# A change to a kernel

A Trainium2 kernel in Tile. Each change is traced through the code before it is run; then its result is given, and at the end why.

## The inputs

From the reference program:

~~~python
D_MODEL = 1024
BATCH = 1
SEQ = 256
DEPTH = 1
MIX_WIDTH = D_MODEL
HEAD_DIM = 64
SWA_Q_HEADS = 8
SWA_KV_HEADS = 2
SWA_GROUP = SWA_Q_HEADS // SWA_KV_HEADS
WINDOW = 128
BLOCK = 128
DIFF_HEADS = 4
DIFF_VDIM = 2 * HEAD_DIM
Q_BLOCK = 128
SWA_Q_COLS = SWA_Q_HEADS * HEAD_DIM
SWA_KV_COLS = SWA_KV_HEADS * HEAD_DIM
DIFF_QK_COLS = DIFF_HEADS * 2 * HEAD_DIM
DIFF_V_COLS = DIFF_HEADS * DIFF_VDIM
IN_COLS = SWA_Q_COLS + 2 * SWA_KV_COLS + 2 * DIFF_QK_COLS + DIFF_V_COLS
SWA_OUT = SWA_Q_HEADS * HEAD_DIM
DIFF_OUT = DIFF_HEADS * DIFF_VDIM
MEM_LEN = 256
CROSS_HEADS = 4
CROSS_HEAD_DIM = D_MODEL // CROSS_HEADS
D_FF = 4 * D_MODEL
ROPE_THETA = 10000.0
NORM_EPS = 1e-5
DEPTH_2 = 2
D_FF_2 = 2816
N_EVEN = (DEPTH_2 + 1) // 2
N_ODD = DEPTH_2 // 2
N_ADA = 9
EPS = 1e-6
NEG_INF = -1e30
CONV_WIDTH = 512
CONV_GROUPS = 8
CONV_TAPS = 3
MLA_HEADS = 8
MLA_NOPE = 64
MLA_ROPE = 32
MLA_V = 64
Q_LORA = 256
KV_LORA = 128
HY_IN = 3 * CONV_WIDTH + Q_LORA + KV_LORA + MLA_ROPE
def setup_inputs(seed=0):
    out = dict(first_inputs(seed))
    for name, value in second_inputs(seed + 1).items():
        if name != "x":
            out[name + "_2"] = value
    return out
def setup_inputs(seed=0):
    import zlib
    import numpy as np
    out = dict(_drawn_inputs(seed))
    spreads = {}
    factors = {'g_mix': 3.006,
     'sinks': 7.919,
     'lambda_q1': 3.711,
     'lambda_k2': 8.0,
     'g_diff': 4.324,
     'g_cross': 8.0,
     'g_mem': 8.0,
     'g_mlp': 3.185,
     'g_final': 2.747,
     'norm_g_2': 5.022,
     'final_g_2': 8.43,
     'hy_q_norm_2': 60.353,
     'hy_kv_norm_2': 64.0,
     'nsa_cmp_pe_2': 57.976,
     'nsa_gate_b_2': 64.0,
     'nsa_cmp_w1_2': 3.115}
    for name, (base, spread) in spreads.items():
        noise = np.random.default_rng([zlib.crc32(name.encode()), seed]).standard_normal(out[name].shape)
        drawn = base * np.exp(spread * noise) if base else spread * noise
        out[name] = __import__('jax').numpy.asarray(drawn.astype(out[name].dtype))
    for name, factor in factors.items():
        out[name] = (out[name] * factor).astype(out[name].dtype)
    return out
~~~

## The kernel

This version passes the check below. Parts that the changes do not touch are left out, as marked.

~~~python
import math
from collections import deque
from contextlib import ExitStack
import numpy as np
import concourse.bass as bass
import concourse.tile as tile
from concourse import mybir
import concourse._compat as _compat
def _warn_once_fixed(msg, *args, **kwargs):
    pass
_compat.warn_once_per_call_stack = _warn_once_fixed
_compat.log.warn_once_per_call_stack = _warn_once_fixed
F = mybir.dt.float32
R = mybir.dt.float32r
B16 = mybir.dt.bfloat16
I32 = mybir.dt.int32
AF = mybir.ActivationFunctionType
OP = mybir.AluOpType
AX = mybir.AxisListType
P = 128
S = 256
D = 1024
KD = D // P
DFF1 = 4096
DFF2 = 2816
NEG = -1e30
RAW_BUFS = 4
SPLIT_BUFS = 5
SPLIT_AHEAD = 3
LEAD = 1
HY = 14
NS = 9
ADA_LAGS = (0, 1, 3, 4)
ADA_GAP = 2
GP = 32
# ... lines 36 to 42 stand in the diff
ROOM = {"first": 0.35, "up": 0.75, "down": 1.2, "none": 0.0}
def _tiles(w):
    K, M = w.shape
    return w.reshape(K // P, P, M // P, P).transpose(0, 2, 1, 3)
def _units(seq):
    T, _, n = seq.shape
    per = 2048 // n
    assert T % per == 0
    u = seq.reshape(T // per, per, P, n).transpose(0, 2, 1, 3)
    return np.ascontiguousarray(u).reshape(T // per, P, per * n)
def pack_pairs(w):
    t = _tiles(w)
    K, M = t.shape[:2]
    t = t.reshape(K, M // 2, 2, P, P).transpose(1, 0, 2, 3, 4)
    return _units(t.reshape(-1, P, P))
def pack_cols(w):
    t = _tiles(w).transpose(1, 0, 2, 3)
    return _units(t.reshape(-1, P, P))
def early_order(K, M):
    kh, mh = K // 2, M // 2
    out = [(m, k) for m in range(mh) for k in range(kh)]
    for m in range(mh):
        out += [(m, k) for k in range(kh, K)] + [(m + mh, k) for k in range(K)]
    return out
def pack_early(w):
    t = _tiles(w)
    return _units(np.stack([t[k, m] for m, k in early_order(*t.shape[:2])]))
def pack_rows(w, kk):
    K, M = w.shape
    u = w.reshape(K // P // kk, kk, P, M).transpose(0, 2, 1, 3)
    return np.ascontiguousarray(u).reshape(K // P // kk, P, kk * M)
def pack_ada(w):
    t = w.reshape(4, 2, P, 9, D).transpose(3, 0, 2, 1, 4)
    return np.ascontiguousarray(t).reshape(36, P, 2048)
def cols(v):
    return np.ascontiguousarray(v.reshape(-1, P).T)
def layout(i):
    a = {}
    g = lambda n: np.asarray(i[n])
    a["xT"] = np.ascontiguousarray(g("x")[0].T.reshape(KD, P, S).transpose(1, 0, 2))
    a["memT"] = np.ascontiguousarray(g("mem")[0].T.reshape(KD, P, S).transpose(1, 0, 2))
    a["pos"] = np.ascontiguousarray(np.broadcast_to(
        np.stack([g("positions")[0], g("positions_2")[0]])[None], (P, 2, S)))
    w = g("w_in")[0]
    q = w[:, :512].reshape(D, 8, 64)
    qp = [np.concatenate([q[:, j], q[:, j + 4]], 1) for j in range(4)]
    wt = np.concatenate([w[:, 512:768]] + qp + [w[:, 768:1792]], 1)
    a["w_in"] = pack_pairs(wt)
    a["w_in_v"] = pack_rows(np.ascontiguousarray(w[:, 1792:]), 4)
    wo = g("w_out")[0]
    o = wo[:512].reshape(8, 64, D)
    rows = [o[h] for j in range(4) for h in (j, j + 4)]
    a["w_out"] = pack_early(np.concatenate(rows + [wo[512:]], 0))
    a["w_cq"] = pack_pairs(g("w_cq")[0])
    a["w_ck"] = pack_pairs(g("w_ckv")[0][:, :D])
    cv = g("w_ckv")[0][:, D:]
    a["w_cv"] = np.concatenate([pack_rows(np.ascontiguousarray(cv[:, h * 512:(h + 1) * 512]), 4)
                                for h in range(2)])
    a["w_co"] = pack_early(g("w_co")[0])
    a["w_up"] = pack_pairs(g("w_up")[0])
    a["w_down"] = pack_cols(g("w_down")[0])
    for l in range(2):
# ... lines 105 to 185 left out
        self.at, o = {}, 0
# ... lines 187 to 190 left out
COLP = Slices([("c", 8), ("g_mix", 8), ("g_cross", 8), ("g_mem", 8), ("g_mlp", 8), ("g_final", 8),
# ... lines 192 to 196 left out
class Step:
    def __init__(self, fn, unit=None, sub=None, raw=False, late=0, more=False):
        self.fn, self.unit, self.sub, self.raw, self.late, self.more = fn, unit, sub, raw, late, more
        self.quiet, self.lazy, self.room = False, 0, ROOM["first"]
# ... lines 201 to 239 left out
class Kernel:
    def __init__(self, tc, ctx, dram, out):
        self.tc, self.nc, self.dram, self.out = tc, tc.nc, dram, out
        pool = lambda n, b, **k: ctx.enter_context(tc.tile_pool(name=n, bufs=b, **k))
        self.const = pool("const", 1)
        self.work = pool("work", 2)
        self.gp = pool("gp", GP)
        self.rawp = pool("rawp", RAW_BUFS)
# ... lines 248 to 269 left out
    def w(self, name, shape, dt=F, tag=None, bufs=2):
        return self.work.tile(shape, dt, name=name, tag=tag or name, bufs=bufs)
    def t(self, name, shape=None, dt=F):
        return self.work.tile(shape or [P, S], dt, name=name, tag="t", bufs=9)
    def c(self, name, shape, dt=F):
        return self.const.tile(shape, dt, name=name, tag=name)
    def ps(self, name, shape, tag, bufs=2, dt=F):
        return self.psum.tile(shape, dt, name=name, tag=tag, bufs=bufs)
# ... lines 278 to 337 left out
        self.live, self.raws, self.next_dma = 0, {}, 0
# ... lines 339 to 346 left out
            t = self.rawp.tile([P, 2048], F, name="raw", tag="raw")
# ... lines 348 to 355 left out
    def pump(self, must, ahead=SPLIT_AHEAD):
# ... lines 357 to 409 left out
    def pairs(self, name, x, kc, evac, unit0=0, npairs=None, st=None, head=0, tags=("mm", "mm"),
# ... lines 411 to 414 left out
        def done(pr, ps, behind=True):
            if st is not None and "rbs" not in st:
                st.setdefault("wait", []).append(lambda: done(pr, ps))
            elif pr == head - 1 and behind:
                st["behind"] = lambda: done(pr, ps, False)
            elif pr < head:
                t = [self.g("un") for _ in range(2)]
                b = [self.w("unb", [P, 1], bufs=4) for _ in range(2)]
# ... lines 423 to 433 left out
        for s0 in range(0, total, sub_tiles):
            def fn(hi, lo, s0=s0):
                for t in range(s0, min(s0 + sub_tiles, total)):
# ... lines 437 to 441 left out
                    if pr < head:
# ... lines 443 to 463 left out
    def singles(self, name, x, kc, evac, early=False, tags=("mm", "mm", "S")):
        steps, state = [], {}
        order = early_order(kc, KD) if early else [(m, k) for m in range(KD) for k in range(kc)]
        for s0 in range(0, KD * kc, 8):
            def fn(hi, lo, s0=s0):
                for t in range(s0, s0 + 8):
                    m, k = order[t]
                    if k == 0:
                        if early and m < KD // 2:
# ... lines 473 to 478 left out
                    first = k == 0 and not (early and m < KD // 2 and m % 2)
                    w = (hi[:, o:o + P], lo[:, o:o + P])
                    if early:
                        self.mm3w(state[m], w, x(k)[:2], start=first, stop=k == kc - 1)
                    else:
                        self.mm2(state[m], w, x(k), start=first, stop=k == kc - 1)
# ... lines 485 to 510 left out
    def norm_part(self, st, c, n, xc, gain, dst=None):
        nc = self.nc
        i = st["i"] = st.get("i", -1) + 1
        if dst is not None:
# ... lines 515 to 518 left out
            if i == n - 1 or "first" in st:
                self.flush()
        if c in st.get("keep", ()):
# ... lines 522 to 524 left out
        for key in ("", "2") if gains else ("",):
# ... lines 526 to 528 left out
            elif st.get("first") and c % 2:
# ... lines 530 to 542 left out
        if i == max(0, min(5, n - 2)) and "first" not in st:
            self.table(AF.Sqrt)
    def norm_sum(self, st, width, eps, tag="O", table=None):
# ... lines 546 to 555 left out
        def inverse(src, e, name):
            sd = self.w("sd", [P, 2])
            self.act(sd, src, AF.Sqrt, scale=1.0 / width, bias=self.eps[e])
            rr = self.w(name, [P, 2], bufs=4)
            nc.vector.reciprocal(rr, sd)
            return rr
        rr = inverse(ps[:, 0:2], eps, "rr")
        if two:
            v = self.w("v2", [P, 2])
            nc.vector.tensor_mul(v, rr, rr)
            nc.vector.tensor_tensor(v, ps[:, 2:4], v, OP.mult)
            r2 = inverse(v, 1e-6, "rr2")
            nc.vector.tensor_mul(r2, r2, rr)
            st["by"] = r2
            st["by1"] = rr
        else:
            st["by"] = rr
            st["rr"] = rr
        if table is not None:
            self.table(table)
    def along(self, out, by):
        for tb in range(2):
            self.mm(out[:, tb * P:tb * P + P], by[:, tb:tb + 1].to_broadcast([P, P]), self.eye)
    def norm_bc(self, st, scale=1.0):
        rb = self.ps("rb", [P, S], "S")
        self.along(rb, st["by"])
        st["rbs"] = self.g("rbs") if st.get("own") else self.w("rbs", [P, S], bufs=1)
        self.act(st["rbs"], rb, scale=scale)
        for f in st.pop("wait", ()):
            f()
    def norm_apply(self, st, gain, shift, c0, c1):
        nc = self.nc
        last = None
        for c in range(c0, c1):
            t = self.t("nt")
            if ("xg", c) in st:
                nc.gpsimd.tensor_tensor(t, st.pop(("xg", c)), st["rbs"], OP.mult)
            else:
                nc.vector.scalar_tensor_tensor(t, self.x[:, c, :], gain(c), st["rbs"], op0=OP.mult, op1=OP.mult)
            hi, lo = self.h_part(c)[:2]
            sh = shift(c)
            self.act(hi, t, AF.Identity, bias=sh)
            if last:
                nc.vector.scalar_tensor_tensor(*last, op0=OP.add, op1=OP.subtract)
            last = (lo, t, sh, hi.bitcast(F))
        nc.vector.scalar_tensor_tensor(*last, op0=OP.add, op1=OP.subtract)
    def shift_cols(self, sh):
        hi, lo = self.h[:, :, 2 * S], self.h[:, :, 2 * S + 1]
        self.act(hi, sh)
        self.nc.vector.tensor_tensor(lo, sh, hi.bitcast(F), OP.subtract)
    def normed(self, st, gs, width=D, eps=1e-6, gain=None, shift=None, head=0, table=None, after=()):
        quiet = lambda xs: [setattr(x, "quiet", True) for x in xs]
        n1 = Step(lambda: self.norm_sum(st, width, eps, table=table))
        n2 = Step(lambda: self.norm_bc(st))
        if not head:
            quiet(gs[:2])
            return gs[:1] + [n1] + gs[1:2] + [n2] + gs[2:]
        def behind():
            self.pump(self.at, SPLIT_AHEAD + 1)
            st["behind"]()
            self.second()
        ap = [Step(lambda c=c: self.norm_apply(st, gain, lambda c: shift()[:, c:c + 1], c, c + 4)) for c in (0, 4)]
        e = 2 * head
        at = 2 if head == 2 else 3
        st["shift"] = shift
        if "two" not in st and head == 2:
            st["keep"] = range(KD)
        def times_gain():
            for c in range(KD):
                st["xg", c] = self.g("xg")
                self.nc.gpsimd.tensor_scalar(st["xg", c], self.x[:, c, :], gain(c), None, op0=OP.mult)
        out = gs[:1] + [n1] + ([Step(times_gain)] if head == 3 else []) + gs[1:at] + [n2] + gs[at:e - 1]
        out += [ap[0]] + gs[e - 1:e] + [ap[1], Step(behind)] + list(after) + gs[e:]
        quiet(gs[:e + 2])
        return out
    def h_dst(self):
        def dst(c):
            if c == 0:
                self.h = self.work.tile([P, KD, 2 * S + 2], R, name="h", tag="h", bufs=1)
            return self.h_part(c)
        return dst
    def h_part(self, c):
        return self.h[:, c, S:2 * S], self.h[:, c, :S], self.h[:, c, :2 * S], None
    def h_src(self):
        return self.h_part
    def room(self, kind, steps):
        for s in steps:
            s.room = ROOM[kind]
        return steps
    def ada_steps(self, l):
        nc = self.nc
        st = {}
        steps = []
        M = self.M[l]
        def piece(s, q, n):
            k = 2 * q + n
            def fn(raw):
                if k == 0:
                    st["acc", s] = self.w("adacc", [P, D], bufs=2)
                acc = st["acc", s]
                src = raw[:, n * D:(n + 1) * D]
                scale = self.sc[:, k:k + 1]
                if k == 0:
                    self.act(acc, src, scale=scale)
                else:
                    nc.vector.scalar_tensor_tensor(acc, src, scale, acc, op0=OP.mult, op1=OP.add)
            return Step(fn, (f"ada{l}", 4 * s + q), raw=True, more=n < 1)
        def rows(r):
            def fn():
                ps = self.ps("ada", [P, 512], "O")
                for s in (2 * r, 2 * r + 1):
                    for jh in range(2) if s < 9 else ():
                        g = (2 * s + jh) % 4
                        self.mm(ps[32 * g:32 * g + 32, :], self.Z, st["acc", s][:, jh * 512:(jh + 1) * 512])
                n = P if r < 4 else 64
                st["sb"] = [self.t("adasb"), self.t("adasb")]
                for b in range(2):
                    self.act(st["sb"][b][:n], ps[:n, b * S:(b + 1) * S])
            return fn
        def post(r):
            def fn():
                M.have.update((2 * r, 2 * r + 1))
                n = P if r < 4 else 64
                sb = st["sb"]
                tp = self.ps("adat", [P, 4, P], "O")
                for c in range(4):
                    nc.tensor.transpose(tp[:, c, :n], sb[c // 2][:n, c % 2 * P:c % 2 * P + P], self.eye[:n, :n])
                for s in (2 * r, 2 * r + 1):
                    if s > 8:
                        continue
                    for jh in range(2):
# ... lines 687 to 703 left out
        units = self.ada_steps(0) + self.ada_steps(1)
        loud = [n for n, s in enumerate(steps) if s.sub is not None and not s.quiet]
        end = next(i for i, n in enumerate(loud) if n >= self.last_stage)
        last = [i for i, n in enumerate(loud) if i >= end and steps[n].room == ROOM["up"]]
        where = {}
        def place(units, at, to, prev=-9):
            total = sum(steps[loud[i]].room for i in range(at, to))
            total -= 5 * ROOM["down"]
            done = 0.0
            for i, unit in enumerate(units):
                while done < total * i / len(units) or steps[loud[at]].room == 0:
                    done += steps[loud[at]].room
                    at += 1
                at = max(at, prev + (2 + ADA_GAP if i % 8 == 0 else 2))
                for x, lag in zip(unit, ADA_LAGS):
                    where.setdefault(loud[at + lag], []).append(x)
                prev = at
        half = len(units) // 2
        before = sum(steps[loud[i]].room for i in range(ADA_FROM, end))
        mid, cum = ADA_FROM, 0.0
        while cum < before * half / (2 * half - ADA_LAST):
            cum += steps[loud[mid]].room
            mid += 1
        place(units[:half], ADA_FROM, mid)
        place(units[half:-ADA_LAST], mid + ADA_GAP + 4, end)
        place(units[-ADA_LAST:], last[0], last[-ADA_LAST])
        out = []
        for n, s in enumerate(steps):
            out.append(s)
            out += where.get(n, ())
        return out
    def scores(self, q, kz, tag="S", mask="caus"):
        ps = self.ps("sc", [P, 3, P], tag)
        if mask == "caus":
            self.mm(ps[:, 0:3:2, :], self.identb, self.mask[:, 0:3:2, :], start=True, stop=False)
        else:
            self.mm(ps, self.identb, self.mask, start=True, stop=False)
        self.mm(ps[:, 0, :], q[:, :P], kz[:, :P], start=False, stop=True)
        self.mm(ps[:, 1:3, :], q[:, P:], kz, start=False, stop=True)
        return ps
    def scores_rows(self, q, k, mask="caus"):
        pss = [self.ps("sc", [P, 3, P], t) for t in "SO"]
        for ps in pss:
            if mask == "caus":
                self.mm(ps[:, 0:3:2, :], self.identb, self.mask[:, 0:3:2, :], start=True, stop=False)
            else:
                self.mm(ps, self.identb, self.mask, start=True, stop=False)
        rows = slice(0, 64), slice(64, P)
        for ps, r in zip(pss, rows):
            self.mm(ps[:, 0, :], q[r, :P], k[r, :P], start=False, stop=True)
        for ps, r in zip(pss, rows):
            self.mm(ps[:, 1:3, :], q[r, P:], k[r], start=False, stop=True)
        return pss
    def softmax(self, ps, sink=None, factor=None, roomy=False):
        nc = self.nc
        nm = self.w("nm", [P, 2], bufs=4)
        ps0, ps1 = ps[:, 0, :], ps[:, 1:3, :].rearrange("p a b -> p (a b)")
        nc.vector.tensor_reduce(nm[:, 0:1], ps0, AX.X, OP.max, negate=True)
        nc.vector.tensor_reduce(nm[:, 1:2], ps1, AX.X, OP.max, negate=True)
        if sink is not None:
            nc.vector.tensor_scalar(nm, nm, self.nsinks[:, sink:sink + 1], None, op0=OP.min)
        if roomy:
            p = self.g("p0")[:, :P], self.g("p0")
        else:
            p = self.w("p", [P, 3 * P], bufs=4)
            p = p[:, :P], p[:, P:]
        sm = self.w("sm", [P, 2], bufs=4)
        self.act(p[0], ps0, AF.Exp, bias=nm[:, 0:1], accum_out=sm[:, 0:1])
        self.act(p[1], ps1, AF.Exp, bias=nm[:, 1:2], accum_out=sm[:, 1:2])
        se = None
        if sink is not None:
            se = self.w("se", [P, 2], bufs=4)
            self.act(se, nm, AF.Exp, bias=self.sinks[:, sink:sink + 1])
        return p, sm, se, factor
    def inv_sum(self, sm, se, factor):
        nc = self.nc
        if se is not None:
            nc.vector.tensor_add(sm, sm, se)
        r = self.w("r", [P, 2], bufs=4)
        nc.vector.reciprocal(r, sm)
        if factor is not None:
            nc.vector.tensor_tensor(r, r, factor, OP.mult)
        return r
    def scale_p(self, p, sm, se, factor):
        nc = self.nc
        r = self.inv_sum(sm, se, factor)
        for n in range(2):
            nc.vector.tensor_scalar(p[n], p[n], r[:, n:n + 1], None, op0=OP.mult)
        return p
    def scores2(self, q, k):
        pss = [self.ps("sc", [P, 3, P], t) for t in "SO"]
        for ps in pss:
            self.mm(ps[:, 0:3:2, :], self.identb, self.mask[:, 0:3:2, :], start=True, stop=False)
        rows = slice(0, 64), slice(64, P)
        for ps, r in zip(pss, rows):
            self.mm(ps[:, 0, :], q[r, :P], k[r, :P], start=False, stop=True)
        for ps, r in zip(pss, rows):
            self.mm(ps[:, 1:3, :], q[r, P:], k[r], start=False, stop=True)
        return pss
    def softmax2(self, pss, factor):
        nc = self.nc
        nm = self.w("nm2", [P, 2, 2], bufs=3)
        p = self.g("p0", shape=[P, 2, P]), self.gp.tile([P, 2, S], F, name="p1", tag="g")
        sm = self.w("sm2", [P, 2, 2], bufs=3)
        for h, ps in enumerate(pss):
            part = ps[:, 0, :], ps[:, 1:3, :].rearrange("p a b -> p (a b)")
            for tb in range(2):
                nc.vector.tensor_reduce(nm[:, tb, h:h + 1], part[tb], AX.X, OP.max, negate=True)
            for tb in range(2):
                self.act(p[tb][:, h, :], part[tb], AF.Exp, bias=nm[:, tb, h:h + 1], accum_out=sm[:, tb, h:h + 1])
        return p, sm, factor
    def scale2(self, p, sm, factor):
        nc = self.nc
        r = self.w("r2", [P, 2, 2], bufs=3)
        nc.vector.reciprocal(r, sm)
        nc.vector.tensor_tensor(r, r, factor, OP.mult)
        for tb in range(2):
            nc.vector.tensor_tensor(p[tb], p[tb], r[:, tb, :, None].to_broadcast([P, 2, P + tb * P]), OP.mult)
        return p
    def transp(self, p, copy=None):
        ps = self.ps("pT", [P, 3, P], "T")
        for s, src in enumerate((p[0], p[1][:, :P], p[1][:, P:])):
            self.nc.tensor.transpose(ps[:, s, :], src, self.eye)
        t = self.w("pTs", [P, 3 * P], bufs=3)
        (copy or self.copy)(t, ps.rearrange("p a b -> p (a b)"))
        return t
    def transp2(self, p, copies=(None, None)):
        return [self.transp((p[0][:, h, :], p[1][:, h, :]), copies[h]) for h in range(2)]
    def pv(self, o, vs, pTs, start=True, stop=True):
        half = [o[64 * n:64 * n + 64] for n in range(2)]
# ... lines 834 to 838 left out
        raw = self.g("ra")
# ... lines 840 to 857 left out
            if scale is None:
                self.nc.vector.tensor_tensor(t, a, rbs, OP.mult)
            else:
                self.nc.vector.scalar_tensor_tensor(t, a, scale, rbs, op0=OP.mult, op1=OP.mult)
        return out
    def split_out(self, ps, name, scale=None):
        pair = self.two(name)
        hi, lo = pair[:2]
        if scale is None:
            self.split(hi, lo, ps)
        else:
            self.act(hi, ps, AF.Copy, scale=scale)
            self.nc.vector.scalar_tensor_tensor(lo, ps, scale, hi.bitcast(F), op0=OP.mult, op1=OP.subtract)
        return pair
    def zeroed(self, name, keep):
        t = self.g(name)
        z = slice(64, 128) if keep == 0 else slice(0, 64)
        self.nc.gpsimd.memset(t[z], 0.0)
        return t
    def load_consts(self):
        nc = self.nc
        colp = self.c("colp", [P, COLP.size])
        cst = self.c("cst", [P, CST.size])
        self.x = self.c("x", [P, KD, S])
        self.table(AF.Sqrt)
        head = COLP.at["g_cross"][0]
        nc.sync.dma_start(colp[:, :head], self.dram["colp"][:, :head])
        nc.sync.dma_start(self.x[:, 0:2, :], self.dram["xT"][:, 0:2, :])
        self.issue(1)
        for c in range(2, KD, 2):
            nc.sync.dma_start(self.x[:, c:c + 2, :], self.dram["xT"][:, c:c + 2, :])
            if c == 2:
                self.rest()
        self.issue(2)
        nc.sync.dma_start(cst, self.dram["cst"])
        nc.sync.dma_start(colp[:, head:], self.dram["colp"][:, head:])
        self.late_loads()
        self.col = lambda n: colp[:, COLP.at[n][0]:COLP.at[n][1]]
        k = lambda n: cst[:, CST.at[n][0]:CST.at[n][1]]
        self.eye, self.eye4, self.perm64, self.permM = k("eye"), k("eye4"), k("perm64"), k("permM")
        self.kzm, self.cadd, self.cmul = k("kz"), k("cadd"), k("cmul")
        self.inv, self.sgn = k("inv"), k("sgn")
        self.norm_g = self.col("norm_g").rearrange("p (l s c) -> p l s c", l=2, s=3)
        self.ada_b = self.col("ada_b").rearrange("p (l s c) -> p l s c", l=2, s=9)
        self.mods = [self.c(f"M{l}", [P, 9, 8]) for l in range(2)]
        self.ones = self.c("ones", [P, P])
        nc.vector.memset(self.ones, 1.0)
        warm = self.otile()
        for n in range(WARM):
            self.mm(warm[:, :P], self.ones, self.ones)
        self.eps = {}
        for e in (1e-5, 1e-6):
            t = self.c(f"eps{e}", [P, 1])
            nc.vector.memset(t, e)
            self.eps[e] = t
    def late_loads(self):
        nc = self.nc
        rowp = self.c("rowp", [P, ROWP.size])
        self.posi = [self.g("posi", I32) for _ in range(2)]
        nc.sync.dma_start(self.posi[0], self.dram["pos"][:, 0, :])
        self.issue(4)
        nc.sync.dma_start(rowp, self.dram["rowp"])
        self.row = lambda n: rowp[:, ROWP.at[n][0]:ROWP.at[n][1]]
        self.mtmp = []
        for n, e in ((0, 384), (384, 640), (640, 896)):
            t = self.w("mtmp", [P, 384], tag="p", bufs=4)
            nc.sync.dma_start(t[:, :e - n], self.dram["cstb"][:, n:e])
            self.mtmp.append((t, n, e))
        nc.sync.dma_start(self.posi[1], self.dram["pos"][:, 1, :])
        self.mem = [self.g("mem") for c in range(KD)]
        for c in range(KD):
            nc.sync.dma_start(self.mem[c], self.dram["memT"][:, c, :])
        self.issue()
    def late_consts(self):
        nc = self.nc
        mv = self.c("maskvz", [P, 7, P], B16)
        mvf = mv.rearrange("p a b -> p (a b)")
        for t, n, e in self.mtmp:
            nc.gpsimd.tensor_copy(mvf[:, n:e], t[:, :e - n])
        self.mask, self.vzm = mv[:, 0:3, :], mv[:, 3:7, :]
        self.identb = self.c("identb", [P, P], B16)
        nc.gpsimd.tensor_copy(self.identb, self.eye)
    def rope_angles(self, n):
        nc = self.nc
        two_pi = 2 * math.pi
        c1 = 6.28125
        c2 = float(np.float32(np.round((two_pi - c1) * 2 ** 20) / 2 ** 20))
        c3 = float(np.float32(two_pi - c1 - c2))
        magic = 1.5 * 2 ** 23
        pi = float(np.nextafter(np.float32(math.pi), np.float32(0)))
        if n == 0:
            self.tab = []
            self.hpi = self.c("hpi", [P, 1])
            nc.vector.memset(self.hpi, math.pi / 2)
        pos = self.t("posf")
        nc.vector.tensor_copy(pos, self.posi[n])
        ang = self.ang = self.g("ang")
        nc.vector.tensor_scalar(ang, pos, self.inv[:, n:n + 1], None, op0=OP.mult)
        kf = self.t("rt2")
        nc.vector.tensor_scalar(kf, ang, 1.0 / two_pi, magic, op0=OP.mult, op1=OP.add)
        nc.vector.tensor_scalar(kf, kf, magic, None, op0=OP.subtract)
        for cc in (c1, c2, c3):
            nc.vector.scalar_tensor_tensor(ang, kf, -cc, ang, op0=OP.mult, op1=OP.add)
        nc.vector.tensor_scalar(ang, ang, pi, -pi, op0=OP.min, op1=OP.max)
    def rope_tables(self, n):
        nc = self.nc
        ang, kf = self.ang, self.t("rt2")
        sn = self.c(f"sin{n}", [P, S])
        cs = self.c(f"cos{n}", [P, S])
        self.act(sn, ang, AF.Sin)
        self.act(kf, ang, AF.Abs)
        self.act(cs, kf, AF.Sin, scale=-1.0, bias=self.hpi)
        nc.vector.tensor_scalar(sn, sn, self.sgn[:, n:n + 1], None, op0=OP.mult)
        self.tab.append((cs, sn))
        if n:
            return
        self.Z = self.c("Z", [P, 32])
        nc.gpsimd.memset(self.Z, 0.0)
        nc.gpsimd.memset(self.Z[:, 0:1], 1.0)
    def more_tables(self):
        nc = self.nc
        self.sc = self.c("sc", [P, KD])
        self.act(self.sc, self.col("c"), AF.Exp, scale=-1.0)
        nc.vector.tensor_scalar(self.sc, self.sc, 1.0, None, op0=OP.add)
        nc.vector.reciprocal(self.sc, self.sc)
        nc.vector.tensor_mul(self.sc, self.sc, self.col("c"))
        self.sinks = self.row("sinks")
        self.nsinks = self.c("nsinks", [P, 8])
        nc.vector.tensor_scalar(self.nsinks, self.sinks, -1.0, None, op0=OP.mult)
        d = self.w("lam", [P, 2], bufs=1)
        for n in range(2):
            t = self.w("lamt", [P, 64], bufs=1)
# ... lines 990 to 995 left out
    def first_block(self):
        nc = self.nc
        steps = [Step(self.load_consts)]
        st = {}
        xs = lambda c: self.x[:, c, :]
        gcol = lambda n: (lambda c: self.col(n)[:, c:c + 1])
        st["first"] = True
        st0 = st
        def first_part():
            for c in range(KD):
                self.norm_part(st0, c, KD, xs(c), gcol("g_mix"), self.h_dst0)
# ... lines 1007 to 1017 left out
        mparts = [Step(lambda c=c: self.norm_part(stm, c, KD, self.mem[c], gcol("g_mem"), mdst)) for c in range(KD)]
# ... lines 1019 to 1059 left out
        ins = self.pairs("w_in", h, KD, evac_in, npairs=7, st=st0)
# ... lines 1061 to 1099 left out
        head, tail = seq[:at8], seq[at8:]
        at4 = head.index(ins[3])
        steps += head[:at4] + merge(head[at4:], mparts)
# ... lines 1103 to 1126 left out
        def dP(hd):
            def fn():
                if hd == 0:
                    dall["o"] = [self.g("od") for _ in range(4)]
                    dall["s"] = self.w("ods", [P, 8], bufs=1)
# ... lines 1132 to 1144 left out
        def dR():
            dall["r"] = self.w("odr", [P, 8], bufs=1)
# ... lines 1147 to 1149 left out
            nc.vector.reciprocal(s, dall["r"])
            for hd in range(4):
                od = dall["o"][hd]
                for tb in range(2):
                    nc.vector.tensor_scalar(od[:, tb * P:tb * P + P], od[:, tb * P:tb * P + P],
                                            s[:, 2 * hd + tb:2 * hd + tb + 1], None, op0=OP.mult)
        def dO(hd):
            def fn():
                tp = self.ps("odT", [P, 2, P], "T")
                od = dall["o"][hd]
                for tb in range(2):
                    nc.tensor.transpose(tp[:, tb, :], od[:, tb * P:tb * P + P], self.eye)
                o[4 + hd] = self.split_out(tp.rearrange("p a b -> p (a b)"), "o", scale=self.gd)
            return Step(fn)
        def gd():
            self.gd = self.c("gd", [P, 1])
            nc.vector.tensor_scalar(self.gd, self.col("g_diff"), 0.8, None, op0=OP.mult)
        datt = [Step(gd)] + rounds(4, lambda n: [dS(n)], lambda n: [dN(n)], lambda n: [dT(n)],
                                   lambda n: [dP(n)], lags=(0, 1, 3, 4))
        dend = [Step(dR), Step(dM)] + [dO(n) for n in range(4)]
        ck, cv = {}, {}
        def evac_ck(pr, ps):
            for m in range(2):
                ck[2 * pr + m] = self.g("ck")
                nc.vector.tensor_tensor(ck[2 * pr + m], ps[:, m, :], stm["rbs"], OP.mult)
        def evac_cv(half):
            def fn(tb, ps):
                for n in range(2):
                    t = cv[tb, 2 * half + n] = self.g("cv")
                    self.scaled(n, t, ps[:, n * S:(n + 1) * S], stm["rr"][:, tb:tb + 1])
            return fn
        def residual(st, gate, gain, plain=False):
            dst = None if plain else self.h_dst()
            def evac(m, ps):
                xc = self.x[:, m, :]
                for part in (ps,) if len(ps.shape) == 2 else (ps[:, 0, :], ps[:, 1, :]):
                    if gate is None:
                        nc.vector.tensor_add(xc, part, xc)
                    else:
                        nc.vector.scalar_tensor_tensor(xc, part, gate(m), xc, op0=OP.mult, op1=OP.add)
                self.norm_part(st, m, KD, xc, gain, dst)
            return evac
        self.residual = residual
        steps += merge(rest + self.pairs("w_ck", hms, KD, evac_ck, npairs=4), att)
        csteps = []
        for half in range(2):
            csteps += self.rowsteps("w_cv", hms, 512, evac_cv(half), unit0=2 * half)
        stc = {}
        osrc = lambda k: o[k]
        outs = self.singles("w_out", osrc, KD, self.residual(stc, None, gcol("g_cross")), True)
        steps += merge(csteps[:6], datt) + csteps[6:7] + dend[:1] + csteps[7:] + dend[1:2] + merge(outs[:2], dend[2:]) + outs[2:]
        cq = {}
        def evac_cq(pr, ps):
            for m in range(2):
                t = cq[2 * pr + m] = self.g("cq")
                nc.vector.scalar_tensor_tensor(t, ps[:, m, :], 1.0 / 16, stc["rbs"], op0=OP.mult, op1=OP.mult)
        cqs = self.pairs("w_cq", h, KD, evac_cq, npairs=4, st=stc)
        xa = {}
        def xS(hd, tb):
            def fn():
                ps = self.ps("sc", [P, S], "S")
                for n in range(2):
                    self.mm(ps, cq[2 * hd + n][:, tb * P:tb * P + P], ck[2 * hd + n], start=n == 0, stop=n == 1)
                nm = self.w("nm", [P, 2], bufs=4)
                nc.vector.tensor_reduce(nm[:, 0:1], ps, AX.X, OP.max, negate=True)
                p = self.w("p", [P, 3 * P], bufs=4)
                sm = self.w("sm", [P, 2], bufs=4)
                self.act(p[:, :S], ps, AF.Exp, bias=nm[:, 0:1], accum_out=sm[:, 0:1])
                r = self.w("r", [P, 2], bufs=4)
                nc.vector.reciprocal(r[:, 0:1], sm[:, 0:1])
                nc.vector.tensor_scalar(p[:, :S], p[:, :S], r[:, 0:1], None, op0=OP.mult)
                xa[hd, tb] = p
            return Step(fn)
        def xT(hd):
            def fn():
                tp = self.ps("pT", [P, 2, S], "T")
                for tb in range(2):
                    p = xa.pop((hd, tb))
                    for n in range(2):
                        nc.tensor.transpose(tp[:, n, tb * P:tb * P + P], p[:, n * P:(n + 1) * P], self.eye)
                xa[hd] = [self.g("xpT"), self.g("xpT")]
                for n in range(2):
                    self.copy(xa[hd][n], tp[:, n, :])
            return Step(fn)
        def xP(hd):
            def fn():
                t = xa.pop(hd)
                for dc in range(2):
                    ps = self.otile()
                    for n in range(2):
                        self.mm(ps, cv[n, hd][:, dc * P:dc * P + P], t[n], start=n == 0, stop=n == 1)
                    o[2 * hd + dc] = self.split_out(ps, "o")
            return Step(fn)
        steps += self.normed(stc, cqs[:2], eps=1e-5)
        steps += [Step(lambda: (self.rope_angles(1), self.rope_tables(1)))] + cqs[2:4]
        steps += cqs[4:5] + [xS(0, 0), xS(0, 1)] + cqs[5:6] + [xS(1, 0), xT(0), xS(1, 1)] + cqs[6:7]
        steps += [xS(2, 0), xT(1), xS(2, 1), xP(0)] + cqs[7:8] + [xT(2), xP(1), xS(3, 0), xS(3, 1)]
        stu = {}
        outs = self.singles("w_co", osrc, KD, residual(stu, None, gcol("g_mlp")), True)
        steps += outs[:1] + [xT(3), xP(2)] + outs[1:2] + [xP(3)] + outs[2:]
        gg = {}
        def evac_up(pr, ps):
            for m, t in enumerate(self.summed(ps)):
                g = gg[2 * pr + m] = self.two("gg")
                def up(g=g, t=t):
                    nc.vector.scalar_tensor_tensor(t, t, 0.0, stu["rbs"], op0=OP.max, op1=OP.mult)
                    self.act(t, t, AF.Square)
                    self.deferred.append(lambda: self.split(g[0], g[1], t))
                self.deferred.append(up)
        gsrc = lambda k: gg[k]
        self.gg, self.gsrc = gg, gsrc
        mlp = self.room("up", self.pairs("w_up", h, KD, evac_up, npairs=16, st=stu, wide=True))
        M = self.M[0]
        st = {}
        def two():
            st["two"] = gcol("g_final")
            g2 = self.c("g2", [P, KD])
            nc.vector.tensor_mul(g2, self.col("g_final"), M[:, 1, :])
            st["gain"] = lambda c: g2[:, c:c + 1]
        steps += self.normed(stu, mlp, eps=1e-5)
        steps.append(Step(two))
        steps += self.room("down", self.singles("w_down", gsrc, 32, residual(st, None, lambda c: st["gain"](c))))
        self.st = st
        def keep_x(c):
            def fn():
                if c == 0:
                    st["rb1"] = self.ps("rb1", [P, S], "S")
                    self.along(st["rb1"], st["by1"])
                nc.vector.scalar_tensor_tensor(xs(c), xs(c), self.col("g_final")[:, c:c + 1], st["rb1"],
                                               op0=OP.mult, op1=OP.mult)
            return Step(fn, late=2 + c)
        self.keep_x = [keep_x(c) for c in range(KD)]
        return steps
    def ff(self, l, f):
        st, nc = self.st, self.nc
        M = self.M[l]
        s0 = 0 if f == 0 else 6
        first, last = (l, f) == (0, 0), (l, f) == (1, 1)
        gain = lambda c: st["gain"](c) if first else M[:, s0 + 1, c:c + 1]
        nxt = {(0, 0): lambda c: self.M[0][:, 4, c:c + 1], (0, 1): lambda c: self.M[1][:, 1, c:c + 1],
               (1, 0): lambda c: self.M[1][:, 4, c:c + 1],
               (1, 1): lambda c: self.col("final_g")[:, c:c + 1]}[l, f]
        gg = self.gg
        def evac(pr, ps, b=None):
            g = gg[pr] = self.two("gg")
            if b:
                s = self.t("ft")
                self.act(s, ps[0], AF.Silu, bias=b[0])
                nc.vector.scalar_tensor_tensor(s, ps[1], b[1], s, op0=OP.add, op1=OP.mult)
                self.deferred.append(lambda: self.split(g[0], g[1], s))
                return
            s, t = self.summed(ps)
            def up():
                self.act(s, s, AF.Silu)
                nc.vector.tensor_mul(s, t, s)
                self.deferred.append(lambda: self.split(g[0], g[1], s))
            self.deferred.append(up)
        head = 3
        gs = self.pairs(f"w13_{l}{f}", self.h_src(), KD, evac, npairs=22, st=st, head=head,
                        biased=evac, wide=True)
        self.room("up", gs)
        steps = self.normed(st, gs, D, 1e-5 if first else 1e-6, gain, lambda: M[:, s0, :], head, AF.Silu,
                            self.keep_x if first else ())
        self.st = {}
        steps += self.room("down", self.singles(
            f"w2_{l}{f}", self.gsrc, 22, self.residual(self.st, lambda m: M[:, s0 + 2, m:m + 1], nxt, plain=last)))
        return steps
    def hybrid(self):
        st, nc = self.st, self.nc
        M = self.M[0]
        xs = lambda c: self.x[:, c, :]
        h = self.h_src()
        z, y, cqn, ckvn = {}, {}, {}, {}
        stq, stk = {"own": True}, {"own": True}
        pend, q, kz, v = {}, {}, {}, {}
        def evac_z(pr, ps):
            for m in range(2):
                i = 2 * pr + m
                src = ps[:, m, :]
                if i < 3:
                    z[i] = src
                    self.norm_part(*((stq, i, 2) if i < 2 else (stk, 0, 1)), src, None)
                elif i == 3:
                    pend["kr"] = self.rope(src, *self.tab[1], self.permM)
                else:
                    c, b = divmod(i - 4, 3)
                    if b == 0:
                        t = z["u"] = self.g("cu")
                        self.act(t, src)
                    elif b == 1:
                        t = z["v"] = self.g("cu")
                        nc.vector.tensor_mul(t, src, z["u"])
                    else:
                        vp = z["v"]
                        a = self.t("ca")
                        cw = lambda j: self.col("conv")[:, 4 * j + c:4 * j + c + 1]
                        self.act(a, vp, scale=cw(2))
                        for j in (1, 2):
                            nc.vector.scalar_tensor_tensor(a[:, j:], vp[:, :S - j], cw(2 - j), a[:, j:],
                                                           op0=OP.mult, op1=OP.add)
                        nc.vector.tensor_mul(a, src, a)
                        y[c] = self.two("y")
                        self.split(y[c][0], y[c][1], a)
        scale = 96 ** -0.5
        zs = self.pairs("hy_in", h, KD, evac_z, npairs=8, st=st, head=2)
        def kr_fin():
            t = self.g("krr")
            pend.pop("kr")([(slice(0, P), t)])
            for hd in range(8):
                kz[hd] = self.g("k")
                nc.gpsimd.tensor_copy(kz[hd][64:96], t[64:96])
        def lora_normed():
            gains = [self.col("q_norm")[:, c:c + 1] for c in range(2)] + [self.col("kv_norm")]
            ts = [self.t("nt") for _ in range(3)]
            for i, t in enumerate(ts):
                rbs = stq["rbs"] if i < 2 else stk["rbs"]
                nc.vector.scalar_tensor_tensor(t, z.pop(i), gains[i], rbs, op0=OP.mult, op1=OP.mult)
            for i, t in enumerate(ts):
                pair = self.two("cqn")
                if i < 2:
                    cqn[i] = pair
                else:
                    ckvn[0] = pair
# ... lines 1373 to 1423 left out
        at, sw = [], {}
# ... lines 1425 to 1444 left out
        at = twos(8, lambda n: [mS(n)], lambda n: [mN(n)], lambda n, m: [mT(n), mT(m)], lambda n, m: [mP(n, m)],
                  lags=(0, 1, 3, 5))
        ysrc = lambda k: y[k]
        self.st = {}
        outs = self.singles("hy_out", ysrc, KD, self.residual(self.st, lambda m: M[:, 5, m:m + 1],
# ... lines 1450 to 1452 left out
    def nsa(self):
        st, nc = self.st, self.nc
# ... lines 1455 to 1470 left out
        ins = self.pairs("nsa_in", h, KD, evac_in, npairs=6, st=st, head=2)
        def blocks():
# ... lines 1473 to 1479 left out
            cmp["bl"] = self.w("bl", [P, 16, 2, 16], tag="big", bufs=1)
# ... lines 1481 to 1503 left out
        def cmp1(m):
            def fn(raw):
# ... lines 1506 to 1511 left out
                cmp["h", m] = self.w("hid", [P, P], bufs=2)
# ... lines 1513 to 1516 left out
        def cmp2(m):
            def fn():
                ps = self.ps("ch", [P, 2, 16], "S")
                self.mm(ps.rearrange("p a b -> p (a b)"), cmp["h", m], self.eye4)
                if m == 0:
                    ht = self.w("ht", [P, 2, 16], bufs=1)
                    self.act(ht, ps, AF.Silu)
                else:
                    ht = self.w("htv", [P, 4, 2, 16], bufs=1)
# ... lines 1526 to 1529 left out
        def cmp3():
            ps = self.ps("kc", [P, 32], "T")
            self.mm(ps, self.col("w2k"), cmp["t", 0].rearrange("p a b -> p (a b)"))
            t = cmp["k"] = self.w("kcz", [P, 32], bufs=1)
# ... lines 1534 to 1540 left out
        def cS(half):
            def fn():
# ... lines 1543 to 1552 left out
                m = self.w("cmx", [P, 16], bufs=1)
# ... lines 1554 to 1590 left out
        def nS(n):
# ... lines 1592 to 1596 left out
            for r, f in zip(NCMP[n // 8], (cS, cN, cT)):
# ... lines 1598 to 1625 left out
        self.st = {}
        outs = self.singles("nsa_out", osrc, KD, self.residual(self.st, lambda m: M[:, 5, m:m + 1],
# ... lines 1628 to 1630 left out
    def finish(self):
        st, nc = self.st, self.nc
        st["keep"] = range(3)
# ... lines 1634 to 1657 left out
    out, held = [], []
# ... lines 1659 to 1666 left out
        held = [h for h in held if h[0] > 0]
# ... lines 1668 to 1679 left out
def kernel(**inputs):
# ... lines 1681 to 1687 left out
    out = nc.dram_tensor("out_T", (P, KD, S), F, kind="ExternalOutput").ap()
# ... lines 1689 to 1693 left out
~~~

## The check

Each version is built for the chip and then run in the instruction-level simulator with its race detector on. The run must end, and the outputs must be finite and agree with the reference within bounds. A version can fail by a data race, a semaphore race, a deadlock, NaN or inf, wrong values, a read of memory that it has not written, or a refusal by the build. The simulator fills memory that was never written with NaN and refuses most reads of bytes that still belong to an earlier tile. Tile gives a tile its slot at its first write; tiles of one tag take their slots in the order in which the code first writes them, while other ready work may be reordered; a deadlock over slots is found when the kernel is built.

## Change 1, to the kernel above

~~~diff
--- before.py
+++ after.py
@@ -32,11 +32,11 @@
 NS = 9
 ADA_LAGS = (0, 1, 3, 4)
 ADA_GAP = 2
-GP = 32
+GP = 31
 PAIRED = {"un", "posi", "mem", "kz", "ra", "tab", "qr", "qd", "kd", "vd", "ck", "cv", "cq", "xpT", "od", "q", "k", "v",
           "kb", "xg", "vcz", "p0", "cu"}
 NFILL = (0, 0, 2, 2, 5, 6)
-NCMP = (1, 2, 3), (0, 1, 3)
+NCMP = (1, 2, 3), (0, 1, 2)
 WARM = 13
 ADA_FROM = 24
 ADA_LAST = 4
@@ -765,7 +765,7 @@
         if roomy:
             p = self.g("p0")[:, :P], self.g("p0")
         else:
-            p = self.w("p", [P, 3 * P], bufs=4)
+            p = self.w("p", [P, 3 * P], bufs=5)
             p = p[:, :P], p[:, P:]
         sm = self.w("sm", [P, 2], bufs=4)
         self.act(p[0], ps0, AF.Exp, bias=nm[:, 0:1], accum_out=sm[:, 0:1])
@@ -920,7 +920,7 @@
         self.row = lambda n: rowp[:, ROWP.at[n][0]:ROWP.at[n][1]]
         self.mtmp = []
         for n, e in ((0, 384), (384, 640), (640, 896)):
-            t = self.w("mtmp", [P, 384], tag="p", bufs=4)
+            t = self.w("mtmp", [P, 384], tag="p", bufs=5)
             nc.sync.dma_start(t[:, :e - n], self.dram["cstb"][:, n:e])
             self.mtmp.append((t, n, e))
         nc.sync.dma_start(self.posi[1], self.dram["pos"][:, 1, :])
@@ -1212,7 +1212,7 @@
                     self.mm(ps, cq[2 * hd + n][:, tb * P:tb * P + P], ck[2 * hd + n], start=n == 0, stop=n == 1)
                 nm = self.w("nm", [P, 2], bufs=4)
                 nc.vector.tensor_reduce(nm[:, 0:1], ps, AX.X, OP.max, negate=True)
-                p = self.w("p", [P, 3 * P], bufs=4)
+                p = self.w("p", [P, 3 * P], bufs=5)
                 sm = self.w("sm", [P, 2], bufs=4)
                 self.act(p[:, :S], ps, AF.Exp, bias=nm[:, 0:1], accum_out=sm[:, 0:1])
                 r = self.w("r", [P, 2], bufs=4)
~~~

### Trace

1. The hunks in order.
   - `GP = 32` to `GP = 31`: the pool `gp` has one slot fewer. Its tiles carry tag "g", as in `self.gp.tile([P, 2, S], F, name="p1", tag="g")`.
   - `NCMP = (1, 2, 3), (0, 1, 3)` to `(0, 1, 2)`: second entry only, used in `for r, f in zip(NCMP[n // 8], (cS, cN, cT))` inside `nS`.
   - `softmax`: tag "p" of `work`, [P, 384] F, `bufs=4` to 5.
   - `late_loads`: `mtmp` tiles, same tag "p", 4 to 5.
   - `xS`: same tag "p", 4 to 5.

2. Space. A "p" slot is 384 × 4 = 1536 bytes per partition. A "g" slot is sized to the largest tile of the tag. The printed `p1` tile is [P, 2, S] F = 2 × 256 × 4 = 2048 bytes, and `softmax2` uses it whole, so a slot is at least 2048 bytes. The change is −2048 + 1536 = −512 bytes or less. Does SBUF overflow? The total falls, so the space question closes on this arithmetic.

3. Tag "p" consistency. The printed users are `mtmp`, `softmax` and `xS`, and all three now say 5. Whether a left-out line also asks for tag "p" with 4 cannot be seen. Shapes are equal at [P, 384], with no new operand and no partition change. No semaphore is hand-written; Tile orders slot reuse by releases.

4. Tag "p" lifetimes. In `late_loads`, three `mtmp` tiles are written by DMA, and `late_consts` reads them with `nc.gpsimd.tensor_copy(mvf[:, n:e], t[:, :e - n])`. Three of five slots are held, against three of four before. In `xS`, the order is xS(0,0), xS(0,1), xS(1,0), xT(0), xS(1,1), xS(2,0), xT(1): three live before xT(0) pops two, then xS(1,1) and xS(2,0) bring three, and xT(1) drops to one. At the end, after xT(2), xS(3,0) and xS(3,1) hold two until xT(3). Peak three for `mtmp` and `xS` fits five; a larger ring only delays reuse.

5. The `gp` ring. Can 31 slots deadlock where 32 built? A slot demand above 31 stalls only if the release depends on work behind the blocked write. First-block counts from printed lines: `posi` two, `mem` eight, which with `PAIRED` may share slots two [P, S] tiles each. The 2048-byte `p1` slot can hold two 1024-byte [P, S] tiles, consistent with the name `PAIRED`. So mem costs about four slots if paired; the body of `g` is left out.

6. The heaviest printed use is `gg`. In `ff`, `gg[pr] = self.two("gg")` for 22 pairs, each a hi and lo of [P, S], 2048 bytes, so one slot each if `two` takes from `gp`. The first MLP has 16 pairs of two: `gg[2 * pr + m]`, m in 0..1, giving 32 entries. These live until `w_down` with kc = 32 consumes them by `x(k)`. In `pack_cols` order, `singles` without `early` walks m over 8 and k over 32, so every gg entry is read for m = 0 and again for m = 7. All 32 must therefore be live together.

7. Question: where does `two` allocate? Its body is left out. `split_out` calls `self.two(name)` for "o", `evac_z` for "y" and "cqn", and `lora_normed` too; none of these names is in `PAIRED`, whose members are single [P, S] tiles. Printed tags of `work` offer no ring of 32 pair slots: "t" has 9, "h" has 1. A pair is exactly the 2048-byte `gp` slot, and GP was 32, equal to the 32 gg entries. The inference that `two` draws one `gp` slot per pair is strong, though not printed.

8. Following it. Entries 0 to 30 fill 31 slots at best, with everything else released. The write of gg[31] (pr = 15, m = 1), `self.split(g[0], g[1], t)`, needs slot 32. The earliest release is gg[0], whose last read is at m = 7, k = 0 of `w_down`. Accumulation for m = 0 needs `gsrc(31)` at k = 31 before its stop, and TensorE runs its matmuls in program order, so m = 7 comes after it. The split waits on a release that waits on the split. That is a cycle at build.

9. `NCMP`. For n // 8 = 1 the third offset goes 3 to 2: cT follows cN one round later, instead of two. cN still precedes cT in order, as in the first entry (1, 2, 3), which also spaces them by one. Tile carries the data dependence, so values hold; names kept in `cmp` are set by the earlier stage.

10. Weighing. The `gp` shortfall would be met first, at the first MLP, on every schedule, while building. The uncertain part is the unseen body of `two`. Forecast: a slot deadlock.

Verdict before the run: it deadlocks (chance of passing: 7 in 100).

### Result

The version deadlocked.

~~~text
DeadlockException: Deadlock detected!
Tile gg_3857 (needed by I-3894, InstActivation from kernel.py::283) is waiting for a slot of tag 'g' of pool 'gp' (bufs=31); all of that tag's slots are held by gg_2907, gg_2908, gg_2967, gg_2968, gg_3031, gg_3032, gg_3091, gg_3092, gg_3156, gg_3157, gg_3216, gg_3217, gg_3280, gg_3281, gg_3340, gg_3341, gg_3404, gg_3405, gg_3464, gg_3465, gg_3528, gg_3529, gg_3597, gg_3598, gg_3672, gg_3673, gg_3732, gg_3733, gg_3793, gg_3794, gg_3856.
Tile raw_3913 (needed by I-3914, InstDMACopy from kernel.py::349) is waiting for a slot of tag 'raw' (without tag= or offset=, a tile's tag is its name) of pool 'rawp' (bufs=4); all of that tag's slots are held by raw_3738, raw_3796, raw_3802, raw_3864.
If the tiles on a line above must be live at the same time, raise bufs= for their tag or give some of them another tag.
  line 1689, in kernel: with tile.TileContext(nc) as tc:
~~~

## Trying a fix

Steps 6 to 8 found it: `gg_3857` is the thirty-second pair, and the message lists 31 `gg` holders for bufs=31. The `raw_3913` wait is likely knock-on. `GP = 31` set it off; tag "g" needs 32 slots, and only that line sizes it.

~~~diff
--- before.py
+++ after.py
@@ -33,5 +33,5 @@
 ADA_LAGS = (0, 1, 3, 4)
 ADA_GAP = 2
-GP = 31
+GP = 32
 PAIRED = {"un", "posi", "mem", "kz", "ra", "tab", "qr", "qd", "kd", "vd", "ck", "cv", "cq", "xpT", "od", "q", "k", "v",
           "kb", "xg", "vcz", "p0", "cu"}
~~~

With 32 slots the last `gg` pair gets its own, as in the passing kernel, so the split no longer waits on a `w_down` read behind it. The fifth "p" slot and the new `NCMP` stay. The new risk is space: 1536 bytes per partition above the passing kernel, whose spare room cannot be totalled from printed lines. `NCMP` could also hide a second fault. Chance of passing: 62 in 100.

The patched version was refused by the build.

~~~text
ValueError: Not enough space for pool "hp" with 40 kb per partition, max_allocated=0 in MemoryType.SB. There was 39.125 kb per partition left
  Pool allocated at kernel.py:243
  line 1690, in kernel: emit(tc, dram, out)
  line 1676, in emit: with ExitStack() as ctx:
~~~

### A second try, on top of the first

The first patch fell short: the build stops while placing pools, so the slot wait cannot be seen either way. Pool "hp" asks for 40 kb and 39.125 kb is left, 896 bytes short. The fifth "p" slot added 384 × 4 = 1536 bytes; the 32 "g" slots gave none back, so the passing kernel had 40.625 kb left. A repair has to free 896 bytes, with both 32 "g" slots and five "p" slots kept. `hid` is [P, P] F with `bufs=2`: 1024 bytes that serve only from `cmp1` to `cmp2`. Its 512-byte tile fits a 1024-byte slot of tag "t", which has nine. Dropping "t" to eight would take room from every stage, and dropping the "p" lines would undo what the change is for.

~~~diff
--- before.py
+++ after.py
@@ -1510,5 +1510,5 @@
                     self.mm(ps[b:b + 32, :], bl[:, j, :, :].rearrange("p a b -> p (a b)"), raw[:, j * P:(j + 1) * P],
                             start=j < 4, stop=j >= 12)
-                cmp["h", m] = self.w("hid", [P, P], bufs=2)
+                cmp["h", m] = self.w("hid", [P, P], tag="t", bufs=9)
                 self.copy(cmp["h", m], ps)
                 if m == 0:
~~~

The ring of `hid` goes, and 39.125 + 1 = 40.125 kb covers the 40 kb of "hp", if no left-out line asks for tag "hid". The new risk is tag "t": up to two of nine slots are held from `cmp1` to `cmp2` while `nsa` runs. The printed "t" tiles are short-lived, so a cycle looks unlikely. The shifted `NCMP` stage could bring a second fault. Chance of passing: 76 in 100.

The patched version passed the check.

The run confirms that 32 "g" slots, five "p" slots, `(0, 1, 2)` and `hid` in tag "t" fit and pass together. Of these, the 32 "g" slots had passed without the rest, in the kernel above, and the patched version was not run on a chip. The patch cures the fault and undoes only the `GP` line. `hid` gives up its own ring and competes for "t" slots. Its "only from `cmp1` to `cmp2`" leans on left-out lines.

## Why change 1 failed

A ring needs a slot for each of the tiles that must be live at the same time, here those whose last read cannot come before the last of them is written. `w_down` without `early` runs k from 0 to 31 for each m, so no `gg` entry is done before the last one is written. `GP = 32` equalled that demand exactly, which protected these lines before the change.

The second rule is space: the "g" slot paid for the fifth "p" slot, so returning it needed bytes from another ring.

On a chip. The build stops while the instructions are being ordered, so no program exists and nothing reaches a chip.

The trace in hindsight. Steps 6 and 8 decided the verdict and hold. Step 7 misplaces one call: `self.two("cqn")` stands in `lora_normed`, while `evac_z` calls only `self.two("y")`; its inference does not depend on that. Steps 5 and 7 rested on the left-out bodies of `g` and `two`, and the first message settled step 7's inference. Step 2 holds for the change as it stood, whose total falls; with `GP = 32` put back, the five "p" slots no longer fit until `hid` gave up its ring. Step 4 found no shortage in tag "p", and no message named one. Step 9 was argued partly without the body of `nS`. The failing version never reached the simulator, but the patched version keeps `(0, 1, 2)`, so that spacing passes there.

To carry over. When a pool's `bufs` is lowered, count the tiles that must be live at the same time, such as those that one consumer loop reads again on every output pass, here 32 `gg` entries for `w_down`, and compare that count with the new number of slots. When the slot is put back, total the space again.
